# A change to a kernel

A Trainium2 kernel in raw Bass. Each change is traced through the code before it is run; then its result is given, and at the end why.

## The inputs

From the reference program:

~~~python
D_MODEL = 1024
BATCH = 1
SEQ = 128
DEPTH = 2
DEC_BATCH = 1
DEC_SEQ = 512
PAST_LEN = 128
GRID_W = 64
HEAD_DIM = 64
N_BRANCH = 4
BRANCH_DIM = D_MODEL // N_BRANCH
NA_HEADS = BRANCH_DIM // HEAD_DIM
NA_WIN_H = 8
NA_WIN_W = 16
NA_QCOLS = 16
NA_KCOLS = 32
SWA_Q_HEADS = BRANCH_DIM // HEAD_DIM
SWA_KV_HEADS = 2
SWA_WINDOW = 128
SWA_BLOCK = 128
FNET_GROUPS = 4
FNET_GROUP_DIM = BRANCH_DIM // FNET_GROUPS
DIFF_HEADS = 4
DIFF_V_DIM = BRANCH_DIM // DIFF_HEADS
DIFF_QK_DIM = DIFF_V_DIM // 2
D_FF = ((-(-8 * D_MODEL // 3)) + 255) // 256 * 256
Q_BLOCK = 128
ROPE_BASE = 10000.0
NORM_EPS = 1e-6
NEG_INF = -1e30
NA_W = NA_HEADS * HEAD_DIM
SWA_QW = SWA_Q_HEADS * HEAD_DIM
SWA_KW = SWA_KV_HEADS * HEAD_DIM
FNET_W = FNET_GROUPS * FNET_GROUP_DIM
DIFF_QKW = DIFF_HEADS * 2 * DIFF_QK_DIM
DIFF_VW = DIFF_HEADS * DIFF_V_DIM
SPLIT_SIZES = (NA_W, NA_W, NA_W, SWA_QW, SWA_KW, SWA_KW, FNET_W, DIFF_QKW, DIFF_QKW, DIFF_VW)
kernel_name = "hybrid_flow_prefix_step"
~~~

The reference program's inputs, by name, type and shape:

~~~text
x_prompt: float32 [1, 128, 1024]
x_sample: float32 [1, 512, 1024]
cache_na_kv: float32 [1, 2, 2, 128, 4, 64]
cache_swa_kv: float32 [1, 2, 2, 128, 2, 64]
cache_diff_kv: float32 [1, 2, 2, 128, 4, 64]
c: float32 [1, 1024]
c_ctx: float32 [1024]
norm1_g: float32 [2, 1024]
norm2_g: float32 [2, 1024]
ada_w: float32 [2, 1024, 6144]
ada_b: float32 [2, 6144]
w_in: float32 [2, 1024, 2304]
na_rpb: float32 [2, 4, 15, 31]
swa_sink: float32 [2, 4]
diff_lambda: float32 [2, 4, 32]
diff_subln_g: float32 [2, 64]
w_branch: float32 [2, 4, 256, 1024]
w_gate: float32 [2, 1024, 4096]
b_gate: float32 [2, 4096]
w_o: float32 [2, 1024, 1024]
w_ffn_in: float32 [2, 1024, 5632]
w_ffn_out: float32 [2, 2816, 1024]
final_norm_g: float32 [1024]
~~~

## The kernel

This version passes the check below. Parts that the changes do not touch are left out, as marked.

~~~python
from contextlib import ExitStack
import math
import numpy as np
import concourse.bass as bass
from concourse import mybir
F32 = mybir.dt.float32
F32R = mybir.dt.float32r
ALU = mybir.AluOpType
ACT = mybir.ActivationFunctionType
AX = mybir.AxisListType
P = 128
DM = 1024
KD = DM // P
NCTX, NLAT = 128, 512
T = NCTX + NLAT
TH = T // 2
TILES = T // P
L = 2
DFF = 2816
HD = 64
GRID_W = 64
PAST = 128
KEYS = NLAT + PAST
# ... lines 24 to 27 left out
NA_Q, SWA_Q, DIFF_Q, NA_K, DIFF_K, SWA_K = 0, 2, 4, 6, 8, 10
IN_A, IN_B = 10, 8
QK = IN_A + 1
V_NA, V_SWA, V_DIFF = 0, 256, 384
NBR = 4
# ... lines 33 to 41 left out
W_IN, GATE, W_O, FF_A, OUT_A, FF_B, OUT_B = range(7)
# ... lines 43 to 50 left out
PAIRS = [("na", t, c) for t in (None, 0, 1, 2, 3) for c in range(2)] + \
        [("swa", t, c) for t in (None, 0, 1, 2, 3) for c in range(2)] + \
        [("df", t, h) for t in (None, 0, 1, 2, 3) for h in range(4)]
NP = len(PAIRS)
F_OF = [sum(1 if k == "df" else 2 for k, _, _ in PAIRS[:p]) for p in range(NP + 1)]
NF = F_OF[NP]
BRANCH_ORDER = (2, 0, 1, 3)
STEPS = KD + 2
TURN_NA, TURN_SWA, TURN_DF = 11, 21, NP
# ... lines 60 to 65 left out
def fill_plan():
    order, at, fill = step_order(), 0, {}
# ... lines 68 to 74 left out
    for p in range(1, NP):
        kind, t, _ = PAIRS[p]
        take(p, "a", 1)
        if p in (TURN_NA, TURN_SWA):
            take(p, "x", 2)
        take(p, "b", 1)
        take(p, "z", 2 if t is None else {"na": 4, "swa": 3, "df": 5}[kind])
    left = order.index((N_GATE - KD, KD)) - at
    take(NP, "a", 1)
    take(NP, "z", left - 1 - KD)
    take(NP, "x", KD)
    take(NP + 1, "a", len(order) - at)
# ... lines 87 to 99 left out
def span_of(kind, t):
    if t is None:
        return 0, 0
    if kind != "swa":
        return 0, 4
    lo, hi = max(0, t - 1), min(3, t + 1)
    return lo, hi - lo + 1
V_N1, V_N2, V_ADAB, V_BG, V_SINK, V_SUBG, V_LAM, V_LI, NV = 0, 8, 16, 64, 96, 100, 101, 229, 231
C_ID, C_ONE, C_RS, C_RD, C_CB, C_SB, C_C1, C_S1, NCC = [i * P for i in range(9)]
def build(nc, xT, ada, adb, win, wgu, wo, wff, wfa, wfb, vec, cond, fgv, cst, rope, dft, bias, ckT, cvt,
          yT, okT, ovt):
    with ExitStack() as ctx:
        def sem(name):
            return ctx.enter_context(nc.semaphore(name))
        def at(off, name, shape, dt=F32):
            return nc.alloc_sbuf_tensor_at(name, shape, dt, offset=off)
# ... lines 116 to 120 left out
        TB = 4 * T
        a_, b_, c_, e_, d_ = room(QK * TB), room(2 * KD * TB), room(TILES * 640 * 4), room(8 * TB), room(KD * TB)
        pts_, ck_ = room(2 * TB), room(5 * PAST * 4)
        prob_, sp_, cv_, bt_ = room(2 * (KEYS + 1) * 4), room(2 * (KEYS + 1) * 4), room(640 * 4), room(2 * KEYS * 4)
        x = at(a_, "x", [P, KD, T])
        rstd, sqacc = at(a_ + KD * TB, "rstd", [P, T]), at(a_ + (KD + 1) * TB, "sqacc", [P, T])
        qk = at(a_, "qk", [P, QK, T])
        H = at(b_, "H", [P, 2, KD, T], F32R)
        adae = at(b_, "adae", [P, 2 * AG_E, 4, KD * P])
        V = at(c_, "V", [P, TILES, 640])
        G = at(c_, "G", [P, 2, FA, T], F32R)
        BR = at(e_, "BR", [P, 2, 4, T], F32R)
        dfs = at(e_, "dfs", [P, 4, 2 * NLAT])
        mg = at(d_, "mg", [P, KD, T])
        xn = mg
        ft, ftp = at(d_, "ft", [P, 2, 2, NLAT]), at(d_ + 16 * NLAT, "ftp", [P, 2, 2, NCTX])
        fs = at(d_, "fs", [P, 2, NS])
        rp = [at(e_ + 2 * TB, "rp0", [P, 2, NLAT]), at(e_ + 6 * TB, "rp1", [P, 2, NLAT])]
        pts, ck = at(pts_, "pts", [P, 2, KEYS]), at(ck_, "ck", [P, 5, PAST])
        prob, sp = at(prob_, "prob", [P, 2, KEYS + 1]), at(sp_, "sp", [P, 2, KEYS + 1])
        cv, bt = at(cv_, "cv", [P, 640]), at(bt_, "bt", [P, 2, KEYS])
        sm = at(prob_, "sm", [P, 4, KD * P])
# ... lines 143 to 148 stand in the diff
        wr = at(room(4 * FA * P * 4), "wr", [P, 2, 2, FA * P], F32R)
        con = at(room(NCC * 4), "con", [P, NCC])
        cds = at(room(KD * 32 * 4), "cds", [P, KD, 32])
        vc = at(room(NV * 4), "vc", [P, NV])
        cd = at(room(KD * 2 * 4), "cd", [P, KD, 2])
        fg = at(room(KD * 4), "fg", [P, KD])
        mod = at(room(48 * 2 * 4), "mod", [P, 48, 2])
        am = at(room(2 * KD * 2 * 4), "am", [P, 2, KD, 2])
        st = at(room(96 * 4), "st", [P, 96])
        assert where <= 229344, where
        nm, rs, rv = st[:, 0:4], st[:, 4:8], st[:, 64:72]
# ... lines 160 to 164 left out
        xs = nc.dram_tensor("xs", (P, KD, T), F32, kind="Internal").ap()
        lp = [ctx.enter_context(nc.psum_tensor(f"lp{i}", [P, 2, 512], F32)) for i in range(2)]
        ss = [ctx.enter_context(nc.psum_tensor(f"ss{i}", [P, 2, 512], F32)) for i in range(2)]
        sflat = [t[:, :, :].rearrange("p a b -> p (a b)") for t in ss]
        def halves(ap):
            return ap.rearrange("p (h t) -> p h t", h=2)
        ld_x, ld_c, ld_v, ld_cd, ld_r, ld_f = [sem(n) for n in ("ld_x", "ld_c", "ld_v", "ld_cd", "ld_r", "ld_f")]
        st_x, ld_d = sem("st_x"), sem("ld_d")
        cond_wide = sem("cond_wide")
        ld_a = [sem(f"ld_a{i}") for i in range(2 * AG_E)]
        ld_m, ld_m2, ada_round = sem("ld_m"), sem("ld_m2"), sem("ada_round")
        grow_out, group_turned = sem("grow_out"), sem("group_turned")
        ld_w = [sem(f"ld_w{i}") for i in range(2)]
        ld_b = [sem(f"ld_b{i}") for i in range(2)]
        ld_ck, ld_cv = sem("ld_ck"), sem("ld_cv")
        st_k, st_y = sem("st_k"), sem("st_y")
        w_hi = [sem(f"w_hi{i}") for i in range(2)]
        w_lo = [sem(f"w_lo{i}") for i in range(2)]
        lin = [sem(f"lin{i}") for i in range(2)]
        drained = [sem(f"drained{i}") for i in range(2)]
        split = sem("split")
        a_hi = sem("a_hi")
        br_hi, br_lo = sem("br_hi"), sem("br_lo")
        norm_x = sem("norm_x")
        h_hi = sem("h_hi")
        a_f = sem("a_f")
        v_f = sem("v_f")
        a_own, v_own = sem("a_own"), sem("v_own")
        sq = sem("sq")
        sqs = sem("sqs")
        nsum = sem("nsum")
        nrt = sem("nrt")
        diag = sem("diag")
        nbc = sem("nbc")
        nrs = sem("nrs")
        cond_ready = sem("cond_ready")
        mods, mod_out = sem("mods"), sem("mod_out")
# ... lines 202 to 207 stand in the diff
        bt_done = sem("bt_done")
        fin = sem("fin")
        SPLITS = (KD, KD, KD, FA, FB)
        SP0 = [sum(SPLITS[:i]) for i in range(6)]
        PER_SPL = SP0[5]
        PER_VF = 1 + KD // 2 + KD
        S_H1, S_MG, S_H2, S_GA, S_GB = range(5)
        HI0, PER_HI = {S_MG: 0, S_GA: KD, S_GB: KD + FA}, KD + FA + FB
        PER_BR = 2 * NBR
        N_DF = sum(1 for k, _, _ in PAIRS if k == "df")
        def odd_h(l, k):
# ... lines 219 to 224 stand in the diff
            last = SLOTS[stage] // 2 - 1
            if not isinstance(j, int) or j < last:
                return l, stage, j + 1, s
            return (l, stage + 1, 0, s) if stage < OUT_B else (l + 1, W_IN, 0, s) if l + 1 < L else None
        ident, ones = con[:, C_ID:C_ID + P], con[:, C_ONE:C_ONE + P]
        class Own:
            def __init__(self, eng, s):
                self.eng, self.s, self.n = eng, s, 0
            def mark(self, ins):
# ... lines 234 to 237 left out
            def step(self, ins):
                self.mark(ins)
                self.wait()
        M_BR = 2
        def merged(i, k):
            return BR[:, i, k, :] if k < M_BR else H[:, i, k, :]
# ... lines 244 to 252 left out
        TURNS = [(c, C_RS) for c in (SWA_Q, SWA_Q + 1, SWA_K)] + [(c, C_RD) for c in (DIFF_Q, DIFF_Q + 1, DIFF_K, DIFF_K + 1)]
        block = ctx.enter_context(nc.Block())
        @block.sync
        def _(sy):
            for started in (*w_lo, *lin, *drained):
# ... lines 258 to 273 left out
            def pair_bias(l, p):
                kind, t, c = PAIRS[p]
                if kind == "na" and t is not None:
                    for u in range(2):
                        if p > 2:
                            sy.wait_ge(s_pre, 2 * (l * NP + p - 1) + u + 1)
                        sy.dma_start(bt[:, u, :], bias[l, t, 2 * c + u]).then_inc(ld_b[u], 16)
                elif kind == "swa" and t is not None and c == 0:
                    lo, n = span_of(kind, t)
                    before = (9, 9, 13, 15)[t]
                    sy.wait_ge(s_pre, 2 * (l * NP + before) + 2)
                    sy.dma_start(bt[:, t % 2, NLAT - n * P:NLAT], bias[l, t, 4, :, lo * P:(lo + n) * P]).then_inc(ld_b[t % 2], 16)
                    sy.dma_start(bt[:, t % 2, NLAT:KEYS], bias[l, t, 4, :, NLAT:KEYS]).then_inc(ld_b[t % 2], 16)
# ... lines 287 to 291 left out
            for l in range(L):
                for c in range(2, IN_A + IN_B):
# ... lines 294 to 298 left out
                    if c == 6:
                        sy.wait_ge(lin[0], 1 + l * PER_DR + 1)
# ... lines 301 to 305 left out
                sy.dma_start(cv[:], cvt[l]).then_inc(ld_cv, 16)
# ... lines 307 to 310 left out
                for s in range(2):
                    sy.wait_ge(drained[s], gate0(l))
# ... lines 313 to 315 left out
                sy.dma_start(ovt[l], V[:, 0, :]).then_inc(st_k, 16)
# ... lines 317 to 323 left out
                sy.wait_ge(s_ready, 2 * NP * (l + 1))
# ... lines 325 to 333 left out
                sy.wait_ge(lin[1], gate0(l) + N_GATE)
# ... lines 335 to 355 left out
                for stage, src in ((OUT_A, wfa), (FF_B, wff), (OUT_B, wfb)):
                    j0 = 0
                    if stage == OUT_B and l + 1 < L:
# ... lines 359 to 361 left out
                        sy.wait_ge(lin[1], 1 + l * PER_DR + D0[OUT_B])
# ... lines 363 to 387 left out
        def _(pe):
            def product(out, w, act, k, first, last):
                for i, (wi, ai) in enumerate(((0, 0), (0, 1), (1, 0))):
                    for h in range(2):
                        mm = pe.matmul(out[:, h, 0:TH], w[wi], act[:, ai, k, h * TH:(h + 1) * TH],
# ... lines 393 to 396 left out
            def chunk(l, stage, j, s, act, kk, ready=None, halfway=None):
                pe.wait_ge(drained[s], 1 + l * PER_DR + D0[stage] + j)
                for n, k in enumerate(kk):
# ... lines 400 to 403 left out
                    mm = product(lp[s], weight_unit(s, n), BR if stage == W_O and k < M_BR else act, k, n == 0, n == len(kk) - 1)
                mm.then_inc(lin[s], 1)
            def first_pair(l, stage, ready):
# ... lines 407 to 410 left out
                for k, s in [(k, s) for k in range(both) for s in range(2)] + [(k, s) for s in range(2) for k in range(both, KD)]:
                    if s == 0:
                        pe.wait_ge(split, l * PER_SPL + SP0[ready] + k + 1)
                    mm = product(lp[s], weight_unit(s, k), H, k, k == 0, k == KD - 1)
                    if k == KD - 1:
                        mm.then_inc(lin[s], 1)
            def weights(l, stage, j, s):
                pe.wait_ge(w_lo[s], 1 + l * PER_SLOT + SLOT0[stage] // 2 + j + 1)
            def fill(l, p, place):
                for n, k in FILL.get((p, place), ()):
                    s = n % 2
                    if k < KD:
                        if k == 0:
                            weights(l, GATE, n // 2, s)
                            pe.wait_ge(drained[0], gate0(l) + n)
                        mm = product(lp[0], weight_unit(s, k), H, k, k == 0, k == KD - 1)
                        if k == KD - 1:
                            mm.then_inc(lin[0], 1)
                    else:
                        if k == KD:
                            pe.wait_ge(drained[1], gate0(l) + n)
                            pe.wait_ge(br_lo, l * PER_BR + 2 * (n // KD) + 2)
                        mm = product(lp[1], weight_unit(s, k), BR, 2 * (n // KD % 2) + k - KD, k == KD, k == STEPS - 1)
                        if k == STEPS - 1:
                            mm.then_inc(lin[1], 1)
            def modulate(rows, units, q):
                for h in range(2):
                    for j in range(4):
                        mm = pe.matmul(rows[32 * j:32 * j + 32, h, :], cds[:, 4 * q + j, :],
                                       units[j][:, h * 512:(h + 1) * 512], start=(q == 0), stop=(q == 1))
                mm.then_inc(ada_round, 1)
            def turn_group(n, col):
                pe.wait_ge(grow_out, n)
                for c in range(KD):
                    mm = pe.matmul(sflat[1][:, col + 2 * c:col + 2 * c + 2], grow[:, c * P:(c + 1) * P], sel,
                                   start=True, stop=True)
                mm.then_inc(group_turned, 1)
            def norm_sum(n):
                pe.wait_ge(ld_c, 16)
                pe.wait_ge(sqs, n)
                for t in range(TILES):
                    mm = pe.matmul(ss[0][:, 0, t:t + 1], sqacc[:, t * P:(t + 1) * P], ones[:, 0:1], start=True, stop=True)
                mm.then_inc(nsum, 1)
            def norm_spread(n):
                for t in range(TILES):
                    pe.wait_ge(diag, n * TILES + t + 1)
                    mm = pe.matmul(sflat[0][:, t * P:(t + 1) * P], ones, rstd[:, t * P:(t + 1) * P], start=True, stop=True)
                mm.then_inc(nbc, 1)
            def unit(p, u):
                kind, t, c = PAIRS[p]
                if kind == "na":
                    return NA_Q + c, NA_K + c, 64 * u, 64, c
                if kind == "swa":
                    return SWA_Q + c, SWA_K, 64 * u, 64, 2
                return DIFF_Q + c // 2, DIFF_K + c // 2, (c % 2) * 64 + 32 * u, 32, 3 + c // 2
            def scores(l, p):
# ... lines 467 to 469 left out
                else:
                    pe.wait_ge(pt_out, l * NF + F_OF[p])
                if 1 <= p <= len(TURNS):
                    pe.wait_ge(rot_read, l * len(TURNS) + p)
                if p == TURN_NA - 1:
                    pe.wait_ge(roped, (l + 1) * len(TURNS))
                if p == 2:
                    pe.wait_ge(ld_ck, 16 * (l + 1))
                lo, n = span_of(kind, t)
                q0 = 0 if t is None else NCTX + t * P
                if n:
                    for u in range(2):
                        qc, kc, r, m, _ = unit(p, u)
                        pe.matmul(sflat[u][:, NLAT - n * P:NLAT], qk[r:r + m, qc, q0:q0 + P],
                                  qk[r:r + m, kc, NCTX + lo * P:NCTX + (lo + n) * P], start=True, stop=True)
                if p:
                    pe.wait_ge(o_out, l * NF + F_OF[p])
                for u in range(2):
                    qc, kc, r, m, cc = unit(p, u)
                    pe.matmul(sflat[u][:, NLAT:KEYS], qk[r:r + m, qc, q0:q0 + P],
                              qk[r:r + m, kc, 0:NCTX] if t is None else ck[r:r + m, cc, :], start=True, stop=True)\
                        .then_inc(s_ready, 1)
            def turn_probs(l, p):
                kind, t, c = PAIRS[p]
                _, n = span_of(kind, t)
                for u in range(F_OF[p + 1] - F_OF[p]):
                    if kind == "df":
                        pe.wait_ge(s_comb, combs(l, p))
                    else:
# ... lines 499 to 508 stand in the diff
                    if l * NF + f >= 2:
                        pe.wait_ge(o_out, l * NF + f - 1)
                    if t is not None:
                        pe.wait_ge(ld_cv, 16 * (l + 1))
                    v0 = {"na": V_NA + (2 * c + u) * HD, "swa": V_SWA + u * HD, "df": V_DIFF + c * HD}[kind]
                    for j in range(4 - n, 5):
                        val = V[:, 0, v0:v0 + HD] if t is None else \
                            cv[:, v0:v0 + HD] if j == 4 else V[:, 1 + lo + j - (4 - n), v0:v0 + HD]
                        mm = pe.matmul(sflat[f % 2][:, KEYS:KEYS + HD], pts[:, f % 2, j * P:(j + 1) * P], val,
                                       start=(j == 4 - n), stop=(j == 4))
                    mm.then_inc(pv_done, 1)
            def turn_branch(l, p):
                for c in range(2):
                    for t in range(TILES):
                        mm = pe.transpose(sflat[c][:, t * P:(t + 1) * P], otm[:, t, c * P:(c + 1) * P], ident)
                    mm.then_inc(bt_done, 1)
# ... lines 525 to 531 left out
            for l in range(L):
# ... lines 533 to 551 left out
                for c in range(IN_A + IN_B):
# ... lines 553 to 562 left out
                    elif c > 1:
                        weights(l, W_IN, c // 2, s)
                        chunk(l, W_IN, c // 2, s, H, range(KD), halfway=turn_late if g is not None else None)
                    if c > IN_A:
# ... lines 567 to 571 left out
                        for t in range(TILES):
                            mm = pe.transpose(sflat[1][:, t * P:(t + 1) * P], tmp[:, 2 + b, t * P:(t + 1) * P], ident)
                        mm.then_inc(turned, 1)
# ... lines 575 to 579 left out
                for c in range(2):
                    pe.wait_ge(v_out, l * NV_TM + NV_TM - 1 + c)
                    for kc in range(4):
                        for i in range(2):
                            pe.matmul(ss[c][:, i, 0:NS], FU[:, 1 + kc, c * P:(c + 1) * P],
                                      dfs[:, kc, i * NLAT:i * NLAT + NS], start=(kc == 0), stop=(kc == 3))
                    for i in range(2):
                        mm = pe.matmul(ss[c][:, i, NLAT - P:NLAT], FU[:, 0, c * P:(c + 1) * P],
                                       con[:, C_C1 + i * P:C_C1 + (i + 1) * P], start=True, stop=True)
                    mm.then_inc(f1, 1)
                for s in range(2):
                    pe.wait_ge(drained[s], gate0(l))
# ... lines 592 to 597 left out
                for c in range(2):
                    for i in range(2):
                        mm = pe.matmul(ss[0][:, c, NLAT - P:NLAT], con[:, C_CB + i * P:C_CB + (i + 1) * P], ftp[:, c, i, :],
                                       start=(i == 0), stop=(i == 1))
                mm.then_inc(f3, 1)
                for p in range(NP + 1):
                    if p:
                        turn_probs(l, p - 1)
                    fill(l, p, "a")
                    if 1 <= p <= len(TURNS):
                        pe.wait_ge(pt_out, l * NF + F_OF[p - 1] + 1)
                        n = p - 1
# ... lines 610 to 619 stand in the diff
                    if p < NP:
                        scores(l, p)
                    fill(l, p, "z")
                pe.wait_ge(sub_d, l + 1)
                turn_branch(l, NP)
                fill(l, NP, "x")
                fill(l, NP + 1, "a")
                for s in range(2):
                    weights(l, W_O, 0, s)
                    chunk(l, W_O, 0, s, H, range(KD), ready=None if s else S_MG)
# ... lines 630 to 676 left out
        def _(act):
            own = Own(act, a_own)
# ... lines 679 to 681 left out
            def weight_hi(at):
                if at is None:
# ... lines 684 to 688 left out
                if stage == GATE and j:
                    act.wait_ge(lin[1], gate0(l) + 2 * j + s - 1)
                elif stage == W_O and isinstance(j, int) and j == 0:
                    act.wait_ge(lin[1], gate0(l) + N_GATE - 1 + s)
                else:
                    act.wait_ge(lin[s], 1 + l * PER_DR + D0[stage] + j)
                act.activation(wr[:, s, 0, 0:w], wst[:, s, 0:w], ACT.Copy).then_inc(w_hi[s], 1)
# ... lines 696 to 698 left out
            def h_hi_part(l, k):
                if k % 2 == 0:
# ... lines 701 to 703 left out
                    own.step(act.activation(xn[:, k, NCTX:T], xn[:, k, NCTX:T], ACT.Identity,
# ... lines 705 to 707 left out
                act.activation(H[:, 0, k, :], xn[:, k, :], ACT.Copy).then_inc(h_hi, 1)
            def gate_tanh(l, jobs):
                for n in jobs:
                    act.wait_ge(lin[0], gate0(l) + n + 1)
                    act.wait_ge(drained[1], gate0(l) + n - 1)
                    i = V_BG + job(n)[2]
                    act.activation(halves(tmp[:, 2 + n % 2, :]), lp[0][:, :, 0:TH], ACT.Tanh,
                                   bias=vc[:, i:i + 1], scale=0.5).then_inc(drained[0], 1)
            def exps(l, p):
                kind, t, c = PAIRS[p]
                _, n = span_of(kind, t)
                lo = NLAT - n * P
                for u in range(2):
                    g = 2 * (l * NP + p) + u
                    act.wait_ge(s_pre, g + 1)
                    if p:
                        act.wait_ge(t_done, l * NF + min(F_OF[p - 1] + u + 1, F_OF[p]))
                    q = g % 4
                    if kind == "swa":
                        src, hi = sp[:, u, lo:KEYS + 1], KEYS + 1
                    elif kind == "na" and n:
                        src, hi = sp[:, u, lo:KEYS], KEYS
                    else:
                        src, hi = sflat[u][:, lo:KEYS], KEYS
                    act.activation(prob[:, u, lo:hi], src, ACT.Exp, bias=nm[:, q:q + 1],
                                   scale=SC_DIFF if kind == "df" else 1.0, accum_out=rs[:, q:q + 1]).then_inc(s_exp, 1)
            def probs_out(l, p):
                kind, t, c = PAIRS[p]
                lo = NLAT - span_of(kind, t)[1] * P
                for u in range(F_OF[p + 1] - F_OF[p]):
                    f = F_OF[p] + u
                    act.wait_ge(t_done, l * NF + f + 1)
                    if l * NF + f >= 2:
                        act.wait_ge(pv_done, l * NF + f - 1)
# ... lines 742 to 749 stand in the diff
            act.activation(cds[:, :, 0:2], tmp[:, 2, 0:2 * KD].rearrange("p (k c) -> p k c", c=2), ACT.Copy)\
                .then_inc(cond_wide, 1)
            act.wait_ge(cond_wide, 1)
            def root_table():
                act.activation(st[:, 84:85], epst, ACT.Sqrt)
            act.wait_ge(ld_x, 16)
            for k in range(KD):
                if k >= 2:
                    act.wait_ge(sqs, k - 1)
                act.activation(tmp[:, 2 + k % 2, :], x[:, k, :], ACT.Square).then_inc(sq, 1)
            def grow_copy(rows, n):
# ... lines 761 to 763 left out
                act.activation(grow[:], rows[:, :, :].rearrange("p a b -> p (a b)"), ACT.Copy).then_inc(grow_out, 1)
            for l in range(L):
# ... lines 766 to 771 left out
                act.activation(rstd[:], sflat[0][:, 0:T], ACT.Copy).then_inc(nrs, 1)
# ... lines 773 to 785 left out
                for c in range(IN_A + IN_B):
                    s = c % 2
                    act.wait_ge(lin[s], 1 + l * PER_DR + c // 2 + 1)
                    if c < IN_A or c == IN_A + NV_TM:
                        to = qk[:, c if c < IN_A else SWA_K, :]
                    else:
                        to = tmp[:, 2 + s, :]
                        if l * NV_TM + c - IN_A - 1 > 0:
                            act.wait_ge(turned, l * NV_TM + c - IN_A - 1)
                    act.activation(halves(to), lp[s][:, :, 0:TH], ACT.Copy, scale=SC_HEAD if c < DIFF_Q else 1.0)\
# ... lines 796 to 802 left out
                own.step(act.activation(bg, bg, ACT.Copy, scale=0.5))
                act.wait_ge(f1, 2 * l + 1)
                act.activation(ft[:, 0, :, 0:NS], ss[0][:, :, 0:NS], ACT.Copy)
                act.activation(ftp[:, 0, :, :], ss[0][:, :, NLAT - P:NLAT], ACT.Copy).then_inc(f2, 1)
                act.wait_ge(f3, l + 1)
                for c in range(2):
                    act.activation(fs[:, c, :], ss[1][:, c, 0:NS], ACT.Copy, scale=(NLAT * HD) ** -0.5).then_inc(f_sin, 1)
                for c in range(2):
                    act.wait_ge(f4, 2 * l + c + 1)
                    act.activation(BR[:, 0, c, :], tmp[:, c, :], ACT.Copy).then_inc(br_hi, 1)
                for p in range(NP + 1):
                    if p:
# ... lines 815 to 821 stand in the diff
                        for place in "axb":
                            jobs_hi(l, ups_in(p, place))
# ... lines 824 to 829 stand in the diff
                branch_hi(l, 3, vc[:, V_SUBG:V_SUBG + 1])
                gate_tanh(l, gates_in(NP, "x"))
                def merged_hi(kk):
                    for k in kk:
                        act.wait_ge(v_f, l * PER_VF + 1 + KD // 2 + k + 1)
                        act.activation(merged(0, k), mg[:, k, :], ACT.Copy, scale=0.5).then_inc(a_hi, 1)
                for n, k in FILL[NP + 1, "a"]:
                    if k == KD - 1:
                        gate_tanh(l, [n])
                        if n == N_GATE - 1:
# ... lines 840 to 845 left out
                def squares(stage, j, sq0):
                    for s in range(2):
                        act.wait_ge(drained[s], 1 + l * PER_DR + D0[stage] + j + 1)
                        act.wait_ge(sqs, sq0 + 2 * j + s - 1)
                        act.activation(tmp[:, 2 + s, :], x[:, 2 * j + s, :], ACT.Square).then_inc(sq, 1)
# ... lines 851 to 858 left out
                for k in range(KD):
                    act.wait_ge(norm_x, (l * 2 + 1) * KD + k + 1)
                    act.activation(H[:, 0, k, 0:NCTX], xn[:, k, 0:NCTX], ACT.Identity, bias=mod[:, 24 + k, 0:1])
                    act.activation(H[:, 0, k, NCTX:T], xn[:, k, NCTX:T], ACT.Identity, bias=mod[:, 24 + k, 1:2])\
                        .then_inc(h_hi, 1)
                grow_copy(ss[1], AG_E + l * (AG_E + AG_L) + AG_L)
                for ff, out, n, f0, sg in ((FF_A, OUT_A, FA, 0, S_GA), (FF_B, OUT_B, FB, FA, S_GB)):
                    def hidden(i, s):
                        act.wait_ge(lin[0], 1 + l * PER_DR + D0[ff] + i + 1)
                        act.activation(halves(tmp[:, 2 + s, :]), lp[0][:, :, 0:TH], ACT.Silu).then_inc(drained[0], 1)
# ... lines 869 to 871 left out
                        act.activation(G[:, 0, i, :] if isinstance(i, int) else G[:, 0, bass.ds(i, 1), :]
                                       .rearrange("p a t -> p (a t)"), tmp[:, s, :], ACT.Copy).then_inc(a_hi, 1)
# ... lines 874 to 898 left out
        def _(ve):
            own = Own(ve, v_own)
            def rstd_of(n):
                ve.wait_ge(nrt, n)
                own.step(ve.reciprocal(rt, rt))
                for t in range(TILES):
                    ve.tensor_scalar(rstd[:, t * P:(t + 1) * P], ident, rt[:, t:t + 1], None, ALU.mult).then_inc(diag, 1)
                ve.wait_ge(nbc, n)
            def sum_square(n, k2):
                ve.wait_ge(sq, n)
                ve.tensor_tensor(sqacc[:], sqacc[:], tmp[:, 2 + k2, :], ALU.add).then_inc(sqs, 1)
                ve.wait_ge(sqs, n)
            def normalised(k, over_rms):
                ve.tensor_tensor(xn[:, k, :], x[:, k, :], over_rms, ALU.mult).then_inc(norm_x, 1)
# ... lines 913 to 918 left out
            def weight_lo(at):
# ... lines 920 to 925 left out
                ve.tensor_tensor(wr[:, s, 1, 0:w], wst[:, s, 0:w], wr[:, s, 0, 0:w].bitcast(F32), ALU.subtract).then_inc(w_lo[s], 1)
# ... lines 927 to 929 left out
            def h_lo_part(l, k):
                ve.wait_ge(h_hi, l * 2 * KD + k + 1)
                ve.tensor_tensor(H[:, 1, k, :], xn[:, k, :], H[:, 0, k, :].bitcast(F32), ALU.subtract).then_inc(split, 1)
# ... lines 933 to 938 left out
            def residual(l, stage, j, s, gate):
                ve.wait_ge(lin[s], 1 + l * PER_DR + D0[stage] + j + 1)
                k = 2 * j + s
                for a, b, c in ((0, NCTX, 0), (NCTX, TH, 1), (TH, T, 1)):
                    h = a // TH
                    m = ve.scalar_tensor_tensor(out=x[:, k, a:b], in0=lp[s][:, h, a - h * TH:b - h * TH],
                                                scalar=mod[:, gate + 2 * j + s, c:c + 1], in1=x[:, k, a:b],
                                                op0=ALU.mult, op1=ALU.add)
                m.then_inc(drained[s], 1)
            def modulation(first, n, turned_groups, col, read=None):
                ve.wait_ge(group_turned, turned_groups)
                for c in range(2):
                    m = ve.tensor_tensor(mod[:, first:first + n, c], sflat[1][:, col + c:col + 2 * n:2],
                                         vc[:, V_ADAB + first:V_ADAB + first + n], ALU.add)
                if read is None:
                    own.step(m)
                else:
                    m.then_inc(read, 1)
            def merge(l, jobs):
                for n in jobs:
                    b, kd, _ = job(n)
                    ve.wait_ge(lin[1], gate0(l) + n + 1)
                    ve.wait_ge(drained[0], gate0(l) + n + 1)
                    gate, up = halves(tmp[:, 2 + n % 2, :]), lp[1][:, :, 0:TH]
                    first, last = n < KD, n >= (NBR - 1) * KD
                    if not first:
                        own.wait()
                    if last and kd:
                        ve.wait_ge(v_f, l * PER_VF + 1 + KD // 2 + kd)
                    ve.scalar_tensor_tensor(out=halves(mg[:, kd, :] if first else tmp[:, 1, :]), in0=gate, scalar=1.0, in1=up,
                                            op0=ALU.add, op1=ALU.mult).then_inc(drained[1], 1)
                    if not first:
                        ve.wait_ge(drained[1], gate0(l) + n + 1)
                        m = ve.tensor_tensor(mg[:, kd, :], mg[:, kd, :], tmp[:, 1, :], ALU.add)
                        if last:
                            m.then_inc(v_f, 1)
                        else:
                            own.mark(m)
            def maxima(l, p):
                kind, t, c = PAIRS[p]
                _, n = span_of(kind, t)
                lo = NLAT - n * P
                for u in range(2):
                    g = 2 * (l * NP + p) + u
                    mx = nm[:, g % 4:g % 4 + 1]
                    S, sink = sflat[u], vc[:, V_SINK + c + 2 * u:V_SINK + c + 2 * u + 1] if kind == "swa" else None
                    ve.wait_ge(s_ready, g + 1)
                    if kind == "swa" or (kind == "na" and n):
                        if g >= 2:
                            ve.wait_ge(s_exp, g - 1)
                    if kind == "swa":
                        ve.tensor_copy(sp[:, u, KEYS:KEYS + 1], sink)
                    if kind == "swa" and not n:
                        own.step(ve.tensor_copy(sp[:, u, lo:KEYS], S[:, lo:KEYS]))
                        ve.tensor_reduce(mx, sp[:, u, lo:KEYS + 1], AX.X, ALU.max, negate=True).then_inc(s_pre, 1)
                    elif kind == "swa" or (kind == "na" and n):
                        if kind == "na":
# ... lines 996 to 1000 left out
                        own.step(ve.tensor_tensor_reduce(
                            out=sp[:, u, lo:KEYS], in0=S[:, lo:KEYS], in1=bt[:, slot, lo:KEYS], scale=1.0,
                            scalar=sink if kind == "swa" else LOWEST, op0=ALU.add, op1=ALU.max, accum_out=mx))
                        ve.tensor_scalar(mx, mx, -1.0, None, ALU.mult).then_inc(s_pre, 1)
                    else:
                        own.step(ve.tensor_reduce(mx, S[:, lo:KEYS], AX.X, ALU.max))
                        ve.tensor_scalar(mx, mx, -(1.0 if kind == "na" else SC_DIFF), None, ALU.mult).then_inc(s_pre, 1)
            def rotate(l, n):
                ve.wait_ge(rot, l * len(TURNS) + n + 1)
                ve.tensor_tensor(tmp[:, 0, 0:NLAT], ss[0][:, 0, :], rp[n >= 3][:, 1, :], ALU.mult).then_inc(rot_read, 1)
            def rotated(l, n):
                c = TURNS[n][0]
                ve.wait_ge(rot_read, l * len(TURNS) + n + 1)
                own.step(ve.tensor_tensor(tmp[:, 1, 0:NLAT], qk[:, c, NCTX:T], rp[n >= 3][:, 0, :], ALU.mult))
                ve.tensor_tensor(qk[:, c, NCTX:T], tmp[:, 0, 0:NLAT], tmp[:, 1, 0:NLAT], ALU.add).then_inc(roped, 1)
                ve.wait_ge(roped, l * len(TURNS) + n + 1)
            def sums(l, p):
                kind, t, c = PAIRS[p]
                lo = NLAT - span_of(kind, t)[1] * P
# ... lines 1020 to 1027 stand in the diff
                                            in1=prob[:, 0, lo:KEYS], op0=ALU.mult, op1=ALU.add).then_inc(s_comb, 1)
# ... lines 1029 to 1037 stand in the diff
                    ve.wait_ge(pv_done, l * NF + f + 1)
                    ve.tensor_scalar(to, sflat[f % 2][:, KEYS:KEYS + HD], rv[:, q8:q8 + 1], None, ALU.mult).then_inc(o_out, 1)
                    if kind == "df":
                        i = tile * 4 + h
                        ve.wait_ge(o_out, l * NF + f + 1)
                        m = ve.tensor_tensor_reduce(out=tmp[:, 0, 0:HD], in0=to, in1=to, scale=1.0, scalar=0.0,
                                                    op0=ALU.mult, op1=ALU.add, accum_out=ssq[:, i:i + 1])
                        if f == NF - 1:
                            m.then_inc(sub_a, 1)
                        else:
                            own.step(m)
            def branch_lo(l, i, gain=None):
                for c in range(2):
# ... lines 1051 to 1057 stand in the diff
                    m.then_inc(br_lo, 1)
            def early(l):
                ve.wait_ge(ld_v, 16 * (l + 1))
                modulation(0, KD * AG_E, AG_E + l * (AG_E + AG_L), MODS_EARLY)
                gains(0, 8, V_N1, 2 * l + 1)
            ve.memset(epst, EPS)
            ve.memset(cds[:], 0.0).then_inc(cond_ready, 1)
            own.step(ve.memset(sqacc[:], 0.0))
            ve.wait_ge(ld_c, 16)
            own.step(ve.tensor_reduce(sel, ident.rearrange("p (j r) -> p r j", j=4)[:, 0:2, :], AX.X, ALU.add))
            for k in range(KD):
                sum_square(k + 1, k % 2)
            for l in range(L):
# ... lines 1071 to 1088 left out
                for c in range(IN_A + IN_B):
                    g = turn_at(l, c)
                    if g is not None:
# ... lines 1092 to 1095 left out
                    if c > IN_A:
                        j = c - 1 - IN_A
                        ve.wait_ge(turned, l * NV_TM + j + 1)
                        to = V[:, :, j * P:(j + 1) * P] if j < 5 else FU[:, :, (j - 5) * P:(j - 4) * P]
                        ve.tensor_copy(to, sflat[1][:, 0:T].rearrange("p (t c) -> p t c", t=TILES)).then_inc(v_out, 1)
                    weight_lo(behind(l, W_IN, c // 2, c % 2))
                for i in range(2):
                    lv = vc[:, V_LAM + 64 * i:V_LAM + 64 * i + 64]
                    m = ve.tensor_tensor_reduce(out=tmp[:, i, 0:32], in0=lv[:, 0:32], in1=lv[:, 32:64], scale=1.0, scalar=0.0,
                                                op0=ALU.mult, op1=ALU.add, accum_out=lam2[:, i:i + 1])
                m.then_inc(v_f, 1)
                ve.wait_ge(a_f, l + 1)
                own.step(ve.tensor_tensor(neglam, lam2[:, 1:2], lam2[:, 0:1], ALU.subtract))
                own.step(ve.tensor_tensor(neglam, neglam, vc[:, V_LI:V_LI + 1], ALU.subtract))
                ve.wait_ge(f1, 2 * l + 2)
                ve.tensor_copy(ft[:, 1, :, 0:NS], ss[1][:, :, 0:NS])
                ve.tensor_copy(ftp[:, 1, :, :], ss[1][:, :, NLAT - P:NLAT]).then_inc(f2, 1)
                ve.wait_ge(f3, l + 1)
                for c in range(2):
                    ve.tensor_scalar(tmp[:, c, 0:NCTX], ss[0][:, c, NLAT - P:NLAT], (NCTX * HD) ** -0.5, None, ALU.mult)
                    ve.wait_ge(f_sin, 2 * l + c + 1)
                    ve.scalar_tensor_tensor(out=tmp[:, c, NCTX:NCTX + NS], in0=ss[0][:, c, 0:NS], scalar=(NLAT * HD) ** -0.5,
                                            in1=fs[:, c, :], op0=ALU.mult, op1=ALU.add)
                    ve.scalar_tensor_tensor(out=tmp[:, c, NCTX + NS:T], in0=ss[0][:, c, NS - 2:0:-1], scalar=(NLAT * HD) ** -0.5,
                                            in1=fs[:, c, NS - 2:0:-1], op0=ALU.mult, op1=ALU.subtract).then_inc(f4, 1)
                for c in range(2):
# ... lines 1122 to 1129 stand in the diff
                        rotate(l, p - 1)
                    if p:
                        outputs(l, p - 1)
                    if 1 <= p < NP:
                        merge(l, ups_of(p - 1))
                    if p < NP:
                        maxima(l, p)
                    if 1 <= p <= len(TURNS):
                        rotated(l, p - 1)
# ... lines 1139 to 1144 stand in the diff
                df = otm[:, :, :].rearrange("p t (h d) -> p t h d", h=4)
                ve.tensor_tensor(df, df, srt.rearrange("p (t h o) -> p t h o", t=TILES, o=1).to_broadcast([P, TILES, 4, HD]),
                                 ALU.mult).then_inc(sub_d, 1)
                own.mark(ve.memset(sqacc[:], 0.0))
                merge(l, ups_of(NP - 1))
                branch_lo(l, 3, vc[:, V_SUBG:V_SUBG + 1])
                def merged_lo(kk):
                    for k in kk:
                        ve.wait_ge(a_hi, ah + HI0[S_MG] + k + 1)
                        ve.scalar_tensor_tensor(out=merged(1, k), in0=mg[:, k, :], scalar=0.5, in1=merged(0, k).bitcast(F32),
                                                op0=ALU.mult, op1=ALU.subtract).then_inc(split, 1)
                for n in ups_in(NP + 1, "a"):
# ... lines 1157 to 1166 left out
                def outer(stage, j, gate, sq0):
                    for s in range(2):
                        residual(l, stage, j, s, gate)
                        if sq0 is not None:
# ... lines 1171 to 1176 left out
                for k in range(KD + 2):
                    if k < KD:
                        for a, b, c in ((0, NCTX, 0), (NCTX, T, 1)):
                            m = ve.scalar_tensor_tensor(out=xn[:, k, a:b], in0=x[:, k, a:b], scalar=am[:, 1, k, c:c + 1],
                                                        in1=sflat[0][:, a:b], op0=ALU.mult, op1=ALU.mult)
                        m.then_inc(norm_x, 1)
                    if k == KD:
                        own.mark(ve.memset(sqacc[:], 0.0))
                    if k == KD + 1:
                        own.wait()
                    if k >= 2:
                        ve.wait_ge(h_hi, (l * 2 + 1) * KD + k - 1)
                        for a, b, c in ((0, NCTX, 0), (NCTX, T, 1)):
                            m = ve.scalar_tensor_tensor(out=H[:, 1, k - 2, a:b], in0=xn[:, k - 2, a:b],
                                                        scalar=mod[:, 24 + k - 2, c:c + 1],
                                                        in1=H[:, 0, k - 2, a:b].bitcast(F32), op0=ALU.add, op1=ALU.subtract)
                        m.then_inc(split, 1)
                for ff, out, n, f0, sg in ((FF_A, OUT_A, FA, 0, S_GA), (FF_B, OUT_B, FB, FA, S_GB)):
                    def hidden(i, s):
                        weight_lo(behind(l, ff, i, 0))
                        ve.wait_ge(lin[1], 1 + l * PER_DR + D0[ff] + i + 1)
                        ve.wait_ge(drained[0], 1 + l * PER_DR + D0[ff] + i + 1)
                        ve.tensor_tensor(halves(tmp[:, s, :]), lp[1][:, :, 0:TH], halves(tmp[:, 2 + s, :]), ALU.mult)\
# ... lines 1200 to 1205 left out
                        ve.tensor_tensor(g[1], tmp[:, s, :], g[0].bitcast(F32), ALU.subtract).then_inc(split, 1)
# ... lines 1207 to 1223 left out
            for k in range(KD):
                ve.scalar_tensor_tensor(out=x[:, k, :], in0=x[:, k, :], scalar=fg[:, k:k + 1], in1=sflat[0][:, 0:T],
                                        op0=ALU.mult, op1=ALU.mult).then_inc(fin, 1)
def constants():
# ... lines 1228 to 1233 left out
    for n, (w, c0) in enumerate(((64, C_RS), (32, C_RD))):
        half, quarter = w // 2, w // 4
        inv = np.float32(10000.0) ** (-np.arange(quarter, dtype=np.float32) * np.float32(2.0) / np.float32(half))
# ... lines 1237 to 1254 left out
def biases(rpb):
    tok = np.arange(NLAT)
# ... lines 1257 to 1274 left out
    I = {k: np.asarray(v) for k, v in inputs.items()}
# ... lines 1276 to 1317 left out
        args.append(nc.dram_tensor(n, shape, F32, kind="ExternalOutput").ap())
# ... lines 1319 to 1327 left out
~~~

## The check

Each version is built for the chip and then run in the instruction-level simulator with its race detector on. The run must end, and the outputs must be finite and agree with the reference within bounds. A version can fail by a data race, a semaphore race, a deadlock, NaN or inf, wrong values, a read of memory that it has not written, or a refusal by the build. The simulator fills memory that was never written with NaN and refuses most reads of bytes that still belong to an earlier tile.

## Change 1, to the kernel above

~~~diff
--- before.py
+++ after.py
@@ -143,6 +143,7 @@
         smc, smc3, smh = at(c_, "smc", [P, 3, KD * P]), at(pts_, "smc3", [P, 1, KD * P]), at(b_, "smh", [P, 4, KD * P])
         o_ = room(TILES * 256 * 4)
         otm, FU = at(o_, "otm", [P, TILES, 256]), at(o_, "FU", [P, TILES, 256])
+        ofm = at(o_, "ofm", [P, 2, T])
         grow = at(room(KD * P * 4), "grow", [P, KD * P])
         tmp = at(room(4 * TB), "tmp", [P, 4, T])
         wst = at(room(2 * FA * P * 4), "wst", [P, 2, FA * P])
@@ -202,6 +203,7 @@
         turned, v_out = sem("turned"), sem("v_out")
         f1, f2, f3, f4, f_sin = [sem(n) for n in ("f1", "f2", "f3", "f4", "f_sin")]
         rot, rot_read, roped = sem("rot"), sem("rot_read"), sem("roped")
+        s_inv = sem("s_inv")
         s_ready, s_pre, s_exp, s_comb = sem("s_ready"), sem("s_pre"), sem("s_exp"), sem("s_comb")
         t_done, pt_out, pv_done, o_out = sem("t_done"), sem("pt_out"), sem("pv_done"), sem("o_out")
         sub_a, sub_s, sub_d = sem("sub_a"), sem("sub_s"), sem("sub_d")
@@ -219,6 +221,8 @@
             return l * PER_VF + (k + 1) // 2
         def gate0(l):
             return 1 + l * PER_DR + D0[GATE]
+        def invs(l, p):
+            return l * (NP - N_DF) + p + 1
         def combs(l, p):
             return l * N_DF + p - (NP - N_DF) + 1
         def behind(l, stage, j, s):
@@ -499,10 +503,32 @@
                         pe.wait_ge(s_exp, 2 * (l * NP + p) + u + 1)
                     for j in range(4 - n, 5):
                         mm = pe.transpose(sflat[u][:, j * P:(j + 1) * P], prob[:, u, j * P:(j + 1) * P], ident)
+                    if kind != "df" and not u:
+                        pe.wait_ge(s_inv, invs(l, p))
+                        q8 = 2 * (l * NP + p) % 8
+                        for i in range(2):
+                            mm = pe.matmul(sflat[0][HD * i:HD * i + HD, KEYS:KEYS + P],
+                                           rv[:, q8 + i:q8 + i + 1].to_broadcast([P, HD]), ident, start=True, stop=True)
                     mm.then_inc(t_done, 1)
             def values(l, p):
                 kind, t, c = PAIRS[p]
                 lo, n = span_of(kind, t)
+                if kind != "df":
+                    f = l * NF + F_OF[p]
+                    pe.wait_ge(pt_out, f + 2)
+                    if f:
+                        pe.wait_ge(o_out, f)
+                    if t is not None:
+                        pe.wait_ge(ld_cv, 16 * (l + 1))
+                    for j in range(4 - n, 5):
+                        for u in range(2):
+                            v0 = V_NA + (2 * c + u) * HD if kind == "na" else V_SWA + u * HD
+                            val = V[:, 0, v0:v0 + HD] if t is None else \
+                                cv[:, v0:v0 + HD] if j == 4 else V[:, 1 + lo + j - (4 - n), v0:v0 + HD]
+                            mm = pe.matmul(sflat[1][HD * u:HD * u + HD, KEYS:KEYS + P], val, pts[:, u, j * P:(j + 1) * P],
+                                           start=(j == 4 - n), stop=(j == 4))
+                    mm.then_inc(pv_done, 2)
+                    return
                 for u in range(F_OF[p + 1] - F_OF[p]):
                     f = F_OF[p] + u
                     pe.wait_ge(pt_out, l * NF + f + 1)
@@ -610,10 +636,7 @@
                         pe.matmul(ss[0][:, 0, :], con[:, TURNS[n][1]:TURNS[n][1] + P], qk[:, TURNS[n][0], NCTX:T],
                                   start=True, stop=True).then_inc(rot, 1)
                     if p in (TURN_NA, TURN_SWA):
-                        pe.wait_ge(pt_out, l * NF + F_OF[p])
-                        turn_branch(l, p)
                         fill(l, p, "x")
-                        pe.wait_ge(br_lo, l * PER_BR + (4 if p == TURN_NA else 6))
                     if p:
                         values(l, p - 1)
                     fill(l, p, "b")
@@ -742,8 +765,15 @@
                     act.activation(pts[:, f % 2, lo:KEYS], sflat[u][:, lo:KEYS], ACT.Copy).then_inc(pt_out, 1)
             def branch_hi(l, i, gain=1.0):
                 for c in range(2):
-                    act.wait_ge(bt_done, l * 6 + 2 * (i - 1) + c + 1)
+                    act.wait_ge(bt_done, 2 * l + c + 1)
                     act.activation(BR[:, 0, 2 * (i % 2) + c, :], sflat[c][:, 0:T], ACT.Copy, scale=gain).then_inc(br_hi, 1)
+            def heads_hi(l, i):
+                act.wait_ge(roped, (l + 1) * len(TURNS))
+                if i == 2:
+                    act.wait_ge(lin[1], gate0(l) + KD)
+                act.wait_ge(o_out, l * NF + 20 * i)
+                for c in range(2):
+                    act.activation(BR[:, 0, 2 * (i % 2) + c, :], ofm[:, c, :], ACT.Copy).then_inc(br_hi, 1)
             act.wait_ge(ld_cd, 16)
             own.step(act.activation(tmp[:, 2, 0:2 * KD], cd[:, :, :].rearrange("p k c -> p (k c)"), ACT.Silu))
             act.wait_ge(cond_ready, 1)
@@ -815,7 +845,6 @@
                         probs_out(l, p - 1)
                     gate_tanh(l, gates_in(p, "a"))
                     if p in (TURN_NA, TURN_SWA):
-                        branch_hi(l, 1 if p == TURN_NA else 2)
                         gate_tanh(l, gates_in(p, "x"))
                     gate_tanh(l, gates_in(p, "b"))
                     if p < NP:
@@ -824,6 +853,8 @@
                         exps(l, p)
                         gate_tanh(l, gates_in(p, "z"))
                         jobs_hi(l, ups_in(p, "z"))
+                        if p + 1 in (TURN_NA, TURN_SWA):
+                            heads_hi(l, 1 if p + 1 == TURN_NA else 2)
                 act.wait_ge(sub_a, l + 1)
                 act.activation(srt, ssq, ACT.Sqrt, bias=epst, scale=1.0 / HD).then_inc(sub_s, 1)
                 gate_tanh(l, gates_in(NP, "z"))
@@ -1020,8 +1051,11 @@
                 g = 2 * (l * NP + p)
                 q, q8 = g % 4, g % 8
                 ve.wait_ge(s_exp, g + 2)
-                own.step(ve.reciprocal(rv[:, q8:q8 + 2], rs[:, q:q + 2]))
-                if kind == "df":
+                inverse_sums = ve.reciprocal(rv[:, q8:q8 + 2], rs[:, q:q + 2])
+                if kind != "df":
+                    inverse_sums.then_inc(s_inv, 1)
+                else:
+                    own.step(inverse_sums)
                     own.step(ve.scalar_tensor_tensor(out=c1[:, 0:1], in0=rs[:, q:q + 1], scalar=neglam,
                                                      in1=rv[:, q8 + 1:q8 + 2], op0=ALU.mult, op1=ALU.mult))
                     ve.scalar_tensor_tensor(out=prob[:, 0, lo:KEYS], in0=prob[:, 1, lo:KEYS], scalar=c1[:, 0:1],
@@ -1029,9 +1063,24 @@
             def outputs(l, p):
                 kind, t, c = PAIRS[p]
                 g = 2 * (l * NP + p)
+                tok = slice(0, P) if t is None else slice((1 + t) * P, (2 + t) * P)
+                out, inv = sflat[1][:, KEYS:KEYS + P], tmp[:, 0, NLAT:NLAT + P]
+                if kind != "df":
+                    ve.wait_ge(pt_out, l * NF + F_OF[p] + 1)
+                    own.step(ve.tensor_copy(inv, sflat[0][:, KEYS:KEYS + P]))
+                if kind == "na":
+                    ve.wait_ge(pv_done, l * NF + F_OF[p] + 2)
+                    ve.tensor_tensor(ofm[:, c, tok], out, inv, ALU.mult).then_inc(o_out, 2)
+                    return
+                if kind == "swa":
+                    ve.wait_ge(pv_done, l * NF + F_OF[p] + 2)
+                    for u in range(2):
+                        a, b = slice(HD * c, HD * c + HD), slice(HD * u, HD * u + HD)
+                        ve.tensor_tensor(ofm[a, u, tok], out[b, :], inv[b, :], ALU.mult).then_inc(o_out, 1)
+                    return
                 for u in range(F_OF[p + 1] - F_OF[p]):
                     f = F_OF[p] + u
-                    h = {"na": 2 * c + u, "swa": c + 2 * u, "df": c}[kind]
+                    h = c
                     tile = 0 if t is None else 1 + t
                     to = otm[:, tile, h * HD:(h + 1) * HD]
                     q8 = (g + u) % 8
@@ -1051,7 +1100,7 @@
                     ve.wait_ge(br_hi, l * PER_BR + 2 * i + c + 1)
                     hi, lo = BR[:, 0, 2 * (i % 2) + c, :].bitcast(F32), BR[:, 1, 2 * (i % 2) + c, :]
                     if gain is None:
-                        m = ve.tensor_tensor(lo, sflat[c][:, 0:T], hi, ALU.subtract)
+                        m = ve.tensor_tensor(lo, ofm[:, c, :], hi, ALU.subtract)
                     else:
                         m = ve.scalar_tensor_tensor(out=lo, in0=sflat[c][:, 0:T], scalar=gain, in1=hi,
                                                     op0=ALU.mult, op1=ALU.subtract)
@@ -1122,8 +1171,6 @@
                     ve.wait_ge(br_hi, l * PER_BR + c + 1)
                     ve.tensor_tensor(BR[:, 1, c, :], tmp[:, c, :], BR[:, 0, c, :].bitcast(F32), ALU.subtract).then_inc(br_lo, 1)
                 for p in range(NP + 1):
-                    if p in (TURN_NA, TURN_SWA):
-                        branch_lo(l, 1 if p == TURN_NA else 2)
                     if 1 <= p <= len(TURNS):
                         if p == 1:
                             ve.wait_ge(ld_r, 32 * (l + 1))
@@ -1139,6 +1186,9 @@
                     if p < NP:
                         sums(l, p)
                         jobs_lo(l, ups_of(p))
+                        if p + 1 in (TURN_NA, TURN_SWA):
+                            branch_lo(l, 1 if p + 1 == TURN_NA else 2)
+                            ve.wait_ge(br_lo, l * PER_BR + (4 if p + 1 == TURN_NA else 6))
                 ve.wait_ge(sub_s, l + 1)
                 own.step(ve.reciprocal(ssq, srt))
                 own.step(ve.tensor_scalar(srt, ssq, vc[:, V_LI + 1:V_LI + 2], None, ALU.mult))
~~~

### Trace

1. The hunks, in order.
   - `ofm` [P,2,T] is placed at `o_` over `otm` and `FU`.
   - `s_inv` and `invs` are added.
   - `turn_probs` adds two matmuls of `rv` into `sflat[0][:, 640:768]`.
   - `values` gains a transposed branch for na/swa into `sflat[1][:, 640:768]`, with `pv_done` += 2.
   - The PE loop loses a `pt_out` wait, `turn_branch` and a `br_lo` wait at p=11 and p=21.
   - `branch_hi` uses 2 `bt_done` per layer, and `heads_hi` is new. ACT calls it at the end of p=10 and p=20.
   - `sums` gives `s_inv` in place of `own.step` for na/swa.
   - `outputs` writes `ofm` through `inv`, which is `tmp[:, 0, 512:640]`.
   - `branch_lo` reads `ofm` and moves to the end of p=10 and p=20, followed by a `br_lo` wait.

2. Sizes and plan. PAIRS holds 10 na, 10 swa and 20 df, so NP=40, N_DF=20 and NF=60, with F_OF[10]=20 and F_OF[20]=40. `ofm` takes 2·640·4 = 5120 bytes, and the room at `o_` is 5·256·4 = 5120. No space grows.

3. The inverse matmul. The stationary operand is `rv[:, q8 + i]` broadcast to [128,64] and the moving one is `ident`, so out[m,q] = rv[q] on partitions 64i..64i+63. Columns 640..767 lie within the second bank of `ss[0]`. `start=True` clears bits over that bank and those quadrants, not data, so the fp32 transposes already in columns 512..639 survive. Base partitions 0 and 64 are column-tile positions, and `modulate` already places outputs at multiples of 32. `q8 = 2 * (l * NP + p) % 8` equals g % 8 in `sums`.

4. Does `s_inv` count correctly? `invs(l,p)` is 20l+p+1: p=0 gives 1, p=19 gives 20, and l=1 p=0 gives 21. DVE increments once per non-df `sums`, in p order. For each pair the PE waits only at u=0, before the matmul. The value matches.

5. Can that wait deadlock? PE iteration p+1 needs DVE `sums(p)`, which needs `s_exp` g+2. The exps already need `s_pre` from `maxima(p)`, which stands after `merge` in the same DVE iteration, so `merge` is not a new dependency. Between `maxima` and `sums` only `rotated` stands, and it waits on DVE's own increments. ACT's exp for u=1 waits `t_done` of p-1, already given. No cycle.

6. `rv` and `rs` reuse. A column of `rv` returns after four pairs, and `rs` after two. Scores of the next pair follow the PE's read of `rv`, and the later exps and reciprocal follow those scores. The lost `own.step` left DVE without a wait, but na/swa outputs no longer read `rv` on DVE; the df arm keeps `own.step(inverse_sums)`.

7. `values` for p=0: f=0, it waits `pt_out` 2, so ACT has finished reading both `sflat` halves. It computes val.T @ pts, which is [64 dims, 128 queries], because `pts` has keys on partitions. F_OF is even here, so `pts[:, u]` is slot f%2. The interleaved accumulations of u=0 and u=1 open groups in one bank, but in quadrants 0–1 and 2–3. The Trainium skill's PSUM page makes a zero region bank × written quadrants, so neither start clears the other.

8. `pv_done` jumps by 2 on the last matmul. Matmuls complete in order, so both heads are done. `probs_out` at f=2 wants 1 and sees 2; at f=40 it wants 39 and sees 40. `o_out` likewise reaches 2 per pair. Is an increment of 2 by a compute instruction legal? The skill's overview lists increments of 1 for compute semaphores, while `then_inc` takes a count. No printed line refuses 2, and this stays the one open build risk.

9. Bank conflicts in `outputs`. The copy of `inv` waits `pt_out` F_OF+1, after ACT has left `sflat[0]`. The PE's next writes are the rotation in bank 0 of `ss[0]`, `values` in `ss[1]`, and scores in the first banks. Second-bank scores follow `pe.wait_ge(o_out, l * NF + F_OF[p])`, so both DVE reads end first. At u=1 the transposes write `sflat[1]` only, away from the copy.

10. Is `inv` clobbered in `tmp[:, 0, :]`? `rotate` and `rotated` use columns 0..511, the df square uses 0..63, `merge` uses `tmp[:, 1]` and tanh uses rows 2 and 3. Column 512 on is also FNet output, but DVE waits `br_hi` before its last FNet read, and ACT has then finished too. `own.step` makes the copy visible before the multiply. The next pair's copy follows `s_ready`, whose scores waited `o_out`.

11. Head placement. For na, head 2c+u belongs in chunk c at partition 64u, which is what the direct write gives. For swa, head c+2u belongs in chunk u at partition 64c, and `ofm[a, u, tok]` with a=64c gives that. The two inputs share start 64u, one in PSUM and one in SBUF, so there is only one PSUM tensor input and no cross-quadrant SBUF pair. Token slices 0:128 to 512:640 cover all of T.

12. `ofm` lifetime. `FU` is read by f1 matmuls, and DVE waited `f1` 2l+2 first. At p=10 DVE runs `outputs(9)`, making `o_out` 20, and ACT waits 20·1. `outputs(10)` comes in iteration 11, after `branch_lo` waited `br_hi` for both chunks and DVE waited `br_lo` 4. At p=20 the counts are 40 and 6, before the first df write to `otm` in iteration 21. Both overwrites are ordered.

13. BR reuse. For i=1 ACT writes `BR[:, 0, 2:4]` over `rp0` (offset 2·TB); `roped` at 7(l+1) closes it. DVE's low half over `rp1` follows its own rotations. For i=2 slot 0 still feeds jobs 0..7; `lin[1]` ≥ gate0+8 closes it. Is it reached before ACT blocks? Ten steps per job makes about 80, and the printed takes give 52 by p=9, 62 by p=11, 102 by p=19 and 106 by p=20. `step_order` is left out, but that leaves over two jobs of slack.

14. Removed waits. The PE's `br_lo` wait guarded `sflat`, which `branch_lo` no longer reads for i=1,2. Up jobs keep their `br_lo` wait of 4 or 6, now given earlier. The removed `pt_out` wait is replaced by the one in `values`: f+2 at p=11, and f+1 at p=21, where the pair is df. `bt_done` now comes only at NP, 2 per layer, and `branch_hi` waits 2l+c+1. The visible lines hold no other user.

15. DVE stalls at the end of p=10 until ACT finishes exps and z-gates. A tanh of job n needs only the merge of n-2, and jobs are ten steps apart against five or six per iteration. No cycle shows.

16. Nothing printed fails. The riskiest new access is ACT's `heads_hi` on `ofm` and BR, closed by `o_out`, `roped` and `lin[1]`. Ahead of any data fault in time would be a refusal of the increments of 2, which nothing shown makes certain. The forecast is a pass.

Verdict before the run: it passes the check (chance of passing: 77 in 100).

### Result

The version passed the check. It also gave the right result on a Trainium2 chip.

## Why change 1 passed

A near version failed with a data race:

~~~text
PsumBankConflict: PSUM bank conflict (core 0): Activation READ(ss0) and the earlier PE WRITE(ss0) both use PSUM bank 5, partitions 0-31, and nothing orders them: the earlier instruction is PE instruction #1122 and engine Activation is only synchronized with PE instructions through #1120.
Prior Instruction I-2063 :  PE Matmult wait:S[s_inv]>=1 out=[dt.float32@ss0_set+640:[[1024, 64], [1, 128]]] in=[dt.float32@con_82_set:[[1024, 128], [1, 128]], dt.float32@st_89_set+64:[[96, 128], [0, 64]]] start_tensor_calc=True stop_tensor_calc=True tile_size=(128, 64) tile_position=(0, 0) 
[cut]
~~~

From that version to this one (the hunks that bear on the fault; 2 others are left out):

~~~diff
--- before.py
+++ after.py
@@ -504,12 +504,11 @@
                     for j in range(4 - n, 5):
                         mm = pe.transpose(sflat[u][:, j * P:(j + 1) * P], prob[:, u, j * P:(j + 1) * P], ident)
+                    if kind != "df" and not u:
+                        pe.wait_ge(s_inv, invs(l, p))
+                        q8 = 2 * (l * NP + p) % 8
+                        for i in range(2):
+                            mm = pe.matmul(sflat[0][HD * i:HD * i + HD, KEYS:KEYS + P],
+                                           rv[:, q8 + i:q8 + i + 1].to_broadcast([P, HD]), ident, start=True, stop=True)
                     mm.then_inc(t_done, 1)
-                if kind != "df":
-                    pe.wait_ge(s_inv, invs(l, p))
-                    q8 = 2 * (l * NP + p) % 8
-                    for u in range(2):
-                        mm = pe.matmul(sflat[0][HD * u:HD * u + HD, KEYS:KEYS + P],
-                                       rv[:, q8 + u:q8 + u + 1].to_broadcast([P, HD]), ident, start=True, stop=True)
-                    mm.then_inc(inv_turned, 1)
             def values(l, p):
                 kind, t, c = PAIRS[p]
@@ -1068,5 +1067,5 @@
                 out, inv = sflat[1][:, KEYS:KEYS + P], tmp[:, 0, NLAT:NLAT + P]
                 if kind != "df":
-                    ve.wait_ge(inv_turned, invs(l, p))
+                    ve.wait_ge(pt_out, l * NF + F_OF[p] + 1)
                     own.step(ve.tensor_copy(inv, sflat[0][:, KEYS:KEYS + P]))
                 if kind == "na":
~~~

The fragile place is the second bank of `ss[0]`. The two inverse-sum matmuls write `sflat[0][:, KEYS:KEYS + P]`, columns 640 to 767. ACT's `probs_out` reads `sflat[0][:, lo:KEYS]`, whose last 128 columns, 512 to 639, lie in the same bank. The Trainium skill's PSUM page gives the rule: two engines may not touch one bank and quadrant at once, disjoint columns included.

Here the matmuls stand under `if kind != "df" and not u:`, before `mm.then_inc(t_done, 1)`, and `mm` is then the last of them. ACT's `act.wait_ge(t_done, l * NF + f + 1)` therefore covers them as well as the transposes. DVE's copy of the same columns waits `pt_out` at `F_OF[p] + 1`, after ACT's read.

The near version issued the matmuls after both `t_done` increments and signalled only `inv_turned`, which ACT's printed wait does not name. Its message shows this: an ACT read and PE instruction I-2063 (`wait:S[s_inv]>=1`, `ss0_set+640`) on bank 5, partitions 0-31, with ACT synchronized only through PE #1120, not #1122. Its DVE copy waited `inv_turned`, which does not order it after ACT's read either; that pair is likely a second conflict from p=7 on, where no `rot` wait orders it, not run.

The trace in hindsight. The forecast was right. Step 9 came nearest: it quotes the `pt_out` wait and places DVE's copy after ACT's read of `sflat[0]`. The trace never closes the pair that failed nearby, ACT's read against the inverse matmuls' write; steps 3 and 4 place the matmuls without saying that u=0's `t_done` follows them. Step 16 names `heads_hi` as riskiest instead.

Step 15's "five or six per iteration" is false: the printed takes give four at p=1, 10, 20, 22 and 23, and seven at a df pair with a tile. Step 13's 52, 62, 102 and 106 recount correctly, but its slack rests on `step_order`, which is left out. The pass settles step 8's doubt: `then_inc(pv_done, 2)` builds and ran on the chip.

To carry over. When a matmul is added into a PSUM bank and quadrant that another engine reads at other columns, check that the new matmul and this reader are ordered, for example that the semaphore this reader waits on is incremented by the new matmul or a later one, or that the new matmul itself waits for this reader, and that the consumer of the new columns, where it is on a different engine from that reader, is ordered against that reader too, directly or through the matmul.
